# A change to a kernel

A Trainium2 kernel in Tile for eight cores. Each change is traced through the code before it is run; then its result is given, and at the end why.

## The inputs

From the reference program:

~~~python
D_MODEL = 2048
BATCH = 1
SEQ = 512
DEPTH = 1
MEM_LEN = 256
DA_HEADS = 4
DA_HEAD_DIM = 128
DA_V_DIM = 2 * DA_HEAD_DIM
RET_HEADS = 4
RET_QK_DIM = 128
RET_V_DIM = 256
MIX_WIDTH = DA_HEADS * DA_V_DIM + RET_HEADS * RET_V_DIM
COL_SIZES = (
    DA_HEADS * 2 * DA_HEAD_DIM,
    DA_HEADS * 2 * DA_HEAD_DIM,
    DA_HEADS * DA_V_DIM,
    RET_HEADS * RET_QK_DIM,
    RET_HEADS * RET_QK_DIM,
    RET_HEADS * RET_V_DIM,
    RET_HEADS * RET_V_DIM,
)
IN_COLS = sum(COL_SIZES)
XATTN_HEADS = 4
XATTN_HEAD_DIM = D_MODEL // XATTN_HEADS
D_FF = ((8 * D_MODEL + 3 * 256 - 1) // (3 * 256)) * 256
BLOCK = 128
CHUNK = 128
NORM_EPS = 1e-6
NEG_INF = -1e30
kernel_name = "hybrid_diffattn_retention_block"
_drawn_inputs = setup_float32
def setup_float32(seed: int = 0) -> dict:
    key = jax.random.key(0)
    ks = jax.random.split(key, 24)
    f32 = jnp.float32
    def w(k, shape, fan_in):
        return jax.random.normal(k, shape, f32) * fan_in ** -0.5
    def gain(k, shape):
        return 1.0 + 0.02 * jax.random.normal(k, shape, f32)
    return {
        "x": jax.random.normal(ks[0], (BATCH, SEQ, D_MODEL), f32),
        "mem": jax.random.normal(ks[1], (BATCH, MEM_LEN, D_MODEL), f32),
        "norm_mix_g": gain(ks[2], (DEPTH, D_MODEL)),
        "w_in": w(ks[3], (DEPTH, D_MODEL, IN_COLS), D_MODEL),
        "lambda_q1": 0.1 * jax.random.normal(ks[4], (DEPTH, DA_HEAD_DIM), f32),
        "lambda_k1": 0.1 * jax.random.normal(ks[5], (DEPTH, DA_HEAD_DIM), f32),
        "lambda_q2": 0.1 * jax.random.normal(ks[6], (DEPTH, DA_HEAD_DIM), f32),
        "lambda_k2": 0.1 * jax.random.normal(ks[7], (DEPTH, DA_HEAD_DIM), f32),
        "da_subln_g": gain(ks[8], (DEPTH, DA_V_DIM)),
        "w_o": w(ks[9], (DEPTH, MIX_WIDTH, D_MODEL), MIX_WIDTH),
        "norm_x_g": gain(ks[10], (DEPTH, D_MODEL)),
        "norm_mem_g": gain(ks[11], (DEPTH, D_MODEL)),
        "w_xq": w(ks[12], (DEPTH, D_MODEL, D_MODEL), D_MODEL),
        "w_xk": w(ks[13], (DEPTH, D_MODEL, D_MODEL), D_MODEL),
        "w_xv": w(ks[14], (DEPTH, D_MODEL, D_MODEL), D_MODEL),
        "w_xo": w(ks[15], (DEPTH, D_MODEL, D_MODEL), D_MODEL),
        "norm_ffn_g": gain(ks[16], (DEPTH, D_MODEL)),
        "w_gate": w(ks[17], (DEPTH, D_MODEL, D_FF), D_MODEL),
        "w_up": w(ks[18], (DEPTH, D_MODEL, D_FF), D_MODEL),
        "w_down": w(ks[19], (DEPTH, D_FF, D_MODEL), D_FF),
        "norm_f_g": gain(ks[20], (D_MODEL,)),
    }
def setup_float32(seed=0):
    import zlib
    import numpy as np
    out = dict(_drawn_inputs(seed))
    spreads = {}
    factors = {'lambda_q1': 6.996,
     'da_subln_g': 5.815,
     'norm_x_g': 8.0,
     'norm_mem_g': 8.0,
     'norm_ffn_g': 4.615,
     'norm_f_g': 2.872}
    for name, (base, spread) in spreads.items():
        noise = np.random.default_rng([zlib.crc32(name.encode()), seed]).standard_normal(out[name].shape)
        drawn = base * np.exp(spread * noise) if base else spread * noise
        out[name] = __import__('jax').numpy.asarray(drawn.astype(out[name].dtype))
    for name, factor in factors.items():
        out[name] = (out[name] * factor).astype(out[name].dtype)
    return out
def setup_inputs():
    return {k: jnp.asarray(v).astype(jnp.bfloat16) for k, v in setup_float32(0).items()}
~~~

## The kernel

This version passes the check below. Parts that the changes do not touch are left out, as marked.

~~~python
import math
import numpy as np
from concourse import mybir
import concourse.bass as bass
BF = mybir.dt.bfloat16
HF = mybir.dt.float16
F32 = mybir.dt.float32
I32 = mybir.dt.int32
ACT = mybir.ActivationFunctionType
ALU = mybir.AluOpType
AX = mybir.AxisListType
G8 = [list(range(8))]
# ... lines 13 to 51 left out
def kernel(tc, ins, outs):
    nc = tc.nc
    V, S, P, T, Q = nc.vector, nc.scalar, nc.gpsimd, nc.tensor, nc.sync
# ... lines 55 to 65 left out
    with tc.sbuf_pool(name="sb", bufs=1) as sp, tc.sbuf_pool(name="wk", bufs=2) as wp, \
# ... lines 67 to 69 left out
        def big():
            return pp.tile([128, 512], F32, name="pb", tag="b")
        def fbank():
            return pf.tile([128, 512], F32, name="pfb", tag="f")
        def small(shape, dt):
            return pq.tile(shape, dt, name="pss", tag="s")
        def collective(srcs, dsts, pats, stream=None):
            with tc.collective(replica_groups=G8, shared_outs=[d for d in dsts], sems=1, stream=stream) as cc:
                (r,) = cc.sems
                tot = 0
                for s, d, pat in zip(srcs, dsts, pats):
                    tot += cc.remote_dma_broadcast_einops(d, s, remote_sem=r, repeat=pat)
                cc.wait_inc(r, tot, acquire=[d for d in dsts])
# ... lines 83 to 86 left out
        gm = sp.tile([128, 2, 16], BF, name="gm")
# ... lines 88 to 101 left out
        idf, cst = idc[:, 0:128], idc[:, 128:136]
        load_x(0, 1)
        load_w(S, pid_a, 0, 1)
        Q.dma_start_transpose(out=gm[:, 0:1, :], in_=ins["norm_mix_g"][0].rearrange("(k p) -> k p", p=128))
# ... lines 106 to 114 left out
        for i, nm in enumerate(("lambda_q1", "lambda_k1", "lambda_q2", "lambda_k2")):
            P.dma_start(out=lamr[:, i, :], in_=ins[nm][0:1, :])
        P.dma_start(out=gsub[:], in_=ins["da_subln_g"][0].rearrange("(t p) -> p t", p=128))
        P.dma_start(out=gxb[:, 0:2], in_=ins["norm_x_g"][0].rearrange("(t p) -> p t", p=128))
        P.dma_start(out=gxb[:, 2:4], in_=ins["norm_ffn_g"][0].rearrange("(t p) -> p t", p=128))
        tabv = tab_d[bass.ds(pid * 128, 128), :]
        Q.dma_start(out=tab[:], in_=tabv[:, 0:1024])
        Q.dma_start(out=idc[:], in_=tabv[:, 1024:1160])
        memT = sp.tile([128, 16, 256], BF, name="memT", tag="G0")
        Q.dma_start_transpose(out=memT[:], in_=mem2d[:, :])
        Q.dma_start_transpose(out=gm[:, 1:2, :], in_=ins["norm_mem_g"][0].rearrange("(k p) -> k p", p=128))
        wvx = sp.tile([128, 16, 256], BF, name="wvx", tag="G1")
        Q.dma_start(out=wvx[:], in_=ins["w_xv"][0].rearrange("(k p) c -> p k c", p=128))
        wk = sp.tile([128, 16, 512], BF, name="wk", tag="D")
        wkv = ins["w_xk"][0].rearrange("(k p) c -> p k c", p=128)
        for a in (0, 8):
            Q.dma_start(out=wk[:, a:a + 8], in_=wkv[:, a:a + 8])
        WqT = sp.tile([128, 4, 2048], BF, name="WqT", tag="B")
        Q.dma_start_transpose(out=WqT[:], in_=ins["w_xq"][0])
        Q.dma_start_transpose(out=xoT[:], in_=x2d[:, bass.ds(pid * 256, 256)])
# ... lines 135 to 137 left out
        def bulk(out, in_, depth=3):
            d = Q.dma_start(out=out, in_=in_)
            if len(paced) >= depth:
                tc.add_manual_dep(d.ins, paced[-depth].ins.name, mybir.DependencyInfo(
                    mybir.DependencyClass.Sync, mybir.DependencyReason.DATA), reason="prefetch depth")
            paced.append(d)
        for dst, nm in ((wo, "w_o"), (wxo, "w_xo")):
            src = ins[nm][0].rearrange("(k p) c -> p k c", p=128)
            for a in (0, 8):
                bulk(dst[:, a:a + 8], src[:, a:a + 8])
        ones = sp.tile([128, 128], F32, name="ones")
        V.memset(ones[:], 1.0)
        mean1 = sp.tile([128, 1], BF, name="mean1")
        V.memset(mean1[:], 1.0 / 2048.0)
        gmf = sp.tile([128, 2, 16], F32, name="gmf")
        V.tensor_copy(gmf[:, 0, :], gm[:, 0, :])
        def rsqrt(out, ms, w):
            m = wp.tile([128, 4], F32, name="nm", tag="nm")
            t = wp.tile([128, 4], F32, name="nt", tag="nt")
            m, t = m[:, 0:w], t[:, 0:w]
            V.tensor_scalar(m, ms, -0.5, -0.5 * EPS, ALU.mult, ALU.add)
            yield
            V.tensor_scalar(out.bitcast(I32), m.bitcast(I32), -0.5, 519526879.0, ALU.mult, ALU.add)
            yield
            for _ in range(2):
                if w == 1:
                    V.tensor_scalar(t, out, out, m, ALU.mult, ALU.mult)
                else:
                    V.tensor_tensor(t, out, out, ALU.mult)
                    yield
                    V.tensor_tensor(t, t, m, ALU.mult)
                yield
                V.scalar_tensor_tensor(out, t, 1.5, out, ALU.add, ALU.mult)
                yield
        def run(*gens):
            gens = list(gens)
            while gens:
                for g in list(gens):
                    try:
                        next(g)
# ... lines 178 to 187 stand in the diff
        def square_group(src, width, a, n, col, first):
            sq = wp.tile([128, n, width], BF, name="sq", tag="rows", bufs=2)
            S.activation(sq[:], src[:, a:a + n, :], ACT.Square)
            m = n // 2
            while m > 1:
                V.tensor_tensor(sq[:, 0:m], sq[:, 0:m], sq[:, m:2 * m], ALU.add)
                m //= 2
            ac = acc[:, col, 0:width]
            if first:
                V.tensor_tensor(ac, sq[:, 0], sq[:, 1], ALU.add)
# ... lines 198 to 215 stand in the diff
            for s in range(4):
                T.matmul(pj[s][:], W[:, k, s * 128:(s + 1) * 128], xg[:, k, :], start=(k == 0), stop=(k == 15))
            for t in range(4):
                T.matmul(pj[4 + t // 2][:, (t % 2) * 256:(t % 2) * 256 + 256], xg[:, k, t * 128:(t + 1) * 128],
                         W[:, k, 512:768], start=(k == 0 and t % 2 == 0), stop=(k == 15), skip_group_check=True)
        scale_x(0)
        proj(0)
        scale_x(1)
        proj(1)
        for k in (2, 3):
            scale_x(k)
        for k in (2, 3):
            proj(k)
        for k in range(4, 8):
            scale_x(k)
        square_group(xT, 512, 0, 4, 0, True)
        for k in range(4, 8):
            proj(k)
        square_group(xT, 512, 4, 4, 0, False)
        for k in range(8, 16):
            scale_x(k)
        square_group(xT, 512, 8, 4, 0, False)
# ... lines 238 to 244 stand in the diff
        V.tensor_copy(gxf[:], gxb[:])
        gda = sp.tile([128, 2], F32, name="gda")
        V.tensor_scalar(gda[:], gsub[:], cst[:, 3:4], None, ALU.mult)
        ltmp = sp.tile([1, 2, 128], F32, name="ltmp")
        ldot = sp.tile([1, 4], F32, name="ldot")
        for i in range(2):
            V.tensor_tensor_reduce(out=ltmp[:, i, :], in0=lamr[:, 2 * i, :], in1=lamr[:, 2 * i + 1, :],
                                   scale=1.0, scalar=0.0, op0=ALU.mult, op1=ALU.add, accum_out=ldot[:, i:i + 1])
# ... lines 253 to 260 stand in the diff
        V.tensor_copy(coef[:, 0:1], cst[:, 0:1])
# ... lines 262 to 273 stand in the diff
        c01 = cv[:, 0:2, :]
        vv = cv[:, 2:4, :].rearrange("p a (b f) -> p (a b) f", b=2)
        Fg = sp.tile([128, 2, 512], F32, name="Fg", tag="T1")
# ... lines 277 to 283 stand in the diff
            yield
            V.tensor_tensor(k0t[:, h], pj[2][:, h], rbx[:, h], ALU.mult)
            yield
            V.scalar_tensor_tensor(q0[:, h], c01[:, 0, h], cst[:, 2:3], kr[:], ALU.mult, ALU.add)
            yield
            V.tensor_tensor(c01[:, 1, h], pj[1][:, h], rbx[:, h], ALU.mult)
            yield
        def values(hf):
            for t in range(2 * hf, 2 * hf + 2):
# ... lines 293 to 322 stand in the diff
                for k in range(16):
                    T.matmul(ps[:, 0:128], wk[:, k, c * 128:(c + 1) * 128], mg[:, k, bass.ds(jt, 128)],
                             start=(k == 0), stop=(k == 15))
                    if k % 8 == 7:
                        yield
                V.tensor_tensor(xkT[:, c, :], ps[:, 0:128], rbm[:, bass.ds(jv, 128)], ALU.mult)
        def fill_m():
            for g in range(4):
                ps = fbank()
                for d in range(4):
                    for c in range(4):
                        T.matmul(ps[:, d * 128:(d + 1) * 128], WqT[:, c, (g * 4 + d) * 128:(g * 4 + d + 1) * 128],
                                 xkT[:, c, :], start=(c == 0), stop=(c == 3))
                    if d % 2:
                        yield
                S.copy(M[:, g * 4:g * 4 + 4, :], ps[:].rearrange("p (d k) -> p d k", d=4))
        def fill_n():
            for h in range(4):
                for j in range(2):
                    ps = fbank()
                    for c in range(4):
                        T.matmul(ps[:, 0:256], xvall[:, 2 * h + c // 2, c % 2, j * 128:(j + 1) * 128],
                                 wxo[:, 4 * h + c, :], start=(c == 0), stop=(c == 3))
                    V.tensor_copy(N[:, 2 * h + j, :], ps[:, 0:256])
                    yield
# ... lines 348 to 354 stand in the diff
        mixed = [sp.tile([128, 2, 256], HF, name="mixed%d" % i) for i in range(2)]
        mixall = [sp.tile([128, 8, 2, 256], HF, name="mixall%d" % i, tag="G%d" % (2 + i)) for i in range(2)]
        hs = [dict() for _ in range(4)]
        def score(i):
            n = (i + 1) * 128
            qs = slice(i * 128, (i + 1) * 128)
            d = hs[i]
            if i < 2:
                b = small([128, 2, 256], F32)
                d["s"] = [b[:, 0, 0:n], b[:, 1, 0:n]]
            else:
                d["s"] = [big()[:, 0:n], big()[:, 0:n]]
            T.matmul(d["s"][0], q0[:, qs], k0t[:, 0:n], start=True, stop=True)
            T.matmul(d["s"][1], c01[:, 1, qs], k1t[:, 0:n], start=True, stop=True)
        def soft(i):
            n = (i + 1) * 128
            u0 = 384 - i * 128
            d = hs[i]
            st = d["st"] = wp.tile([128, 8], F32, name="st", tag="st")
            d["e"] = []
            for c in range(2):
                bt = wp.tile([128, 512], F32, name="bt", tag="bt", bufs=3)
                V.tensor_tensor_reduce(out=bt[:, 0:n], in0=d["s"][c], in1=biasT[:, u0:u0 + n], scale=-1.0,
                                       scalar=3.0e38, op0=ALU.add, op1=ALU.min, accum_out=st[:, c:c + 1])
                e = wp.tile([128, 512], HF, name="e%d" % c, tag="e%d" % c)
                S.activation(e[:, 0:n], bt[:, 0:n], ACT.Exp, bias=st[:, c:c + 1], scale=-1.0,
# ... lines 381 to 407 stand in the diff
            d = hs[i]
# ... lines 409 to 472 stand in the diff
        x2 = sp.tile([128, 2, 512], F32, name="x2", tag="T1")
        x2b = sp.tile([128, 2, 512], BF, name="x2b", tag="T5")
        def hilo(pl, o, ms, n):
            V.tensor_copy(pl[:, o:o + n], ms)
            V.tensor_tensor(pl[:, o + n:o + 2 * n], ms, pl[:, o:o + n], ALU.subtract)
        def residual(hf, banks, res, xt, gcol, name, dt):
            ts = slice(hf * 256, hf * 256 + 256)
            pl = wp.tile([128, 516], dt, name="pl" + name, tag="pl")
            sq = wp.tile([128, 2, 256], BF, name="sq" + name, tag="rows", bufs=2)
            for c in range(2):
                V.tensor_tensor(xt[:, c, ts], banks[c], res[:, c, ts], ALU.add)
                S.activation(sq[:, c, :], xt[:, c, ts], ACT.Square)
                V.tensor_scalar(pl[:, c * 256:(c + 1) * 256], xt[:, c, ts], gxf[:, gcol + c:gcol + c + 1], None, ALU.mult)
            ps = small([128, 2], F32)
            for t in range(2):
                for c in range(2):
                    T.matmul(ps[:, t:t + 1], sq[:, c, t * 128:(t + 1) * 128], mean1[:], start=(c == 0), stop=(c == 1))
            hilo(pl, 512, ps[:], 2)
            return pl
        def half_stats(every, name):
            ms = wp.tile([128, 2], F32, name="hss" + name, tag="hss")
            V.tensor_reduce(ms[:], every[:, :, 512:516].rearrange("p r (h t) -> p t r h", h=2), AX.XY, ALU.add)
            r = sp.tile([128, 2], F32, name="hr" + name)
            run(rsqrt(r[:], ms[:], 2))
            return r
        x1all = [sp.tile([128, 8, 516], HF, name="x1all%d" % i, tag=("D" if i == 0 else "G0")) for i in range(2)]
        PTall = [sp.tile([128, 8, 256], HF, name="PTall%d" % i, tag="T%d" % (2 + i)) for i in range(2)]
        x2all = [sp.tile([128, 8, 516], BF, name="x2all%d" % i, tag=("G2" if i == 0 else "G0")) for i in range(2)]
        def out_proj(hf):
            banks = [big(), big()]
            for c in range(2):
                for k in range(16):
                    T.matmul(banks[c][:, 0:256], wo[:, k, c * 128:(c + 1) * 128], mixall[hf][:, k // 2, k % 2, :],
                             start=(k == 0), stop=(k == 15))
            pl = residual(hf, [b[:, 0:256] for b in banks], xoT, x1, 0, "a", HF)
            collective([pl[:]], [x1all[hf][:]], ["R p f -> S p R f"], stream=hf)
        cs = [dict() for _ in range(2)]
        def cross_scores(hf):
            d = cs[hf]
            ps = big()[:, 0:256].rearrange("p (t k) -> p t k", t=2)
            for t in range(2):
                for k in range(16):
                    T.matmul(ps[:, t, :], x1all[hf][:, k // 2, (k % 2) * 256 + t * 128:(k % 2) * 256 + t * 128 + 128],
                             M[:, k, :], start=(k == 0), stop=(k == 15))
            r1 = half_stats(x1all[hf], "a%d" % hf)
# ... lines 518 to 521 left out
            nm = sp.tile([128, 2], F32, name="nm%d" % hf)
            V.tensor_reduce(nm[:], ps, AX.X, ALU.max)
            V.tensor_tensor(sm[:, 0, :], nm[:], rs[:, 1, :], ALU.mult)
            E = d["E"] = wp.tile([128, 2, 128], F32, name="E%d" % hf, tag="f1k", bufs=4)
            for t in range(2):
                S.activation(E[:, t, :], ps[:, t, :], ACT.Exp, bias=sm[:, 0, t:t + 1], scale=rs[:, 0, t:t + 1],
                             accum_out=sm[:, 1, t:t + 1])
            d["all"] = sp.tile([128, 8, 4], F32, name="small_all%d" % hf)
            collective([sm[:].rearrange("p a t -> p (a t)")], [d["all"][:]], ["R p f -> S p R f"], stream=hf)
        def cross_merge(hf):
            d = cs[hf]
            pr = sp.tile([128, 2, 4], F32, name="pr%d" % hf)
            V.tensor_copy(pr[:], d["all"][:, bass.ds(pairv, 2), :])
            mn = sp.tile([128, 2], F32, name="mn%d" % hf)
            V.tensor_tensor(mn[:], pr[:, 0, 0:2], pr[:, 1, 0:2], ALU.min)
            dm = sp.tile([128, 3, 2], F32, name="dm%d" % hf)
            for j in range(2):
                V.tensor_tensor(dm[:, j, :], mn[:], pr[:, j, 0:2], ALU.subtract)
            V.tensor_tensor(dm[:, 2, :], mn[:], d["sm"][:, 0, :], ALU.subtract)
            em = sp.tile([128, 3, 2], F32, name="em%d" % hf)
            S.activation(em[:], dm[:], ACT.Exp)
            V.tensor_tensor(em[:, 0:2, :], em[:, 0:2, :], pr[:, :, 2:4], ALU.mult)
            V.tensor_tensor(em[:, 0, :], em[:, 0, :], em[:, 1, :], ALU.add)
            V.reciprocal(em[:, 0, :], em[:, 0, :])
            V.tensor_tensor(em[:, 2, :], em[:, 2, :], em[:, 0, :], ALU.mult)
            Pn = sp.tile([128, 2, 128], HF, name="Pn%d" % hf)
            pt = small([128, 2, 128], HF)
            for t in range(2):
                V.tensor_scalar(Pn[:, t, :], d["E"][:, t, :], em[:, 2, t:t + 1], None, ALU.mult)
                T.transpose(pt[:, t, :], Pn[:, t, :], idh[:])
            PT = sp.tile([128, 2, 128], HF, name="PT%d" % hf)
            V.tensor_copy(PT[:], pt[:])
            collective([PT[:].rearrange("p t f -> p (t f)")], [PTall[hf][:]], ["R p f -> S p R f"], stream=hf)
        def cross_out(hf):
            ts = slice(hf * 256, hf * 256 + 256)
            banks = [big(), big()]
            for c in range(2):
                for k in range(8):
                    T.matmul(banks[c][:, 0:256], N[:, k, c * 128:(c + 1) * 128], PTall[hf][:, k, :],
                             start=(k == 0), stop=(k == 7))
            pl = residual(hf, [b[:, 0:256] for b in banks], x1, x2, 2, "b", BF)
# ... lines 563 to 578 stand in the diff
        wdB = sp.tile([128, 12, 256], BF, name="wdB", tag="G1")
        def wd(k):
            return wdA[:, k, :] if k < 32 else wdB[:, k - 32, :]
        wdv = ins["w_down"][0].rearrange("(r q) c -> r q c", q=704)
# ... lines 583 to 596 stand in the diff
        hall = [[haD[:, 0], haD[:, 1], hC[:, 0:2048].rearrange("p (r c f) -> p r c f", r=8, c=1)],
                [hC[:, 4096:8192].rearrange("p (r c f) -> p r c f", r=8, c=2), hG[:],
                 hC[:, 2048:4096].rearrange("p (r c f) -> p r c f", r=8, c=1)]]
        hst = [sp.tile([64, 8, 256], BF, name="hst%d" % i, tag="G3") for i in range(2)]
        hpkt = sp.tile([128, 2, 4, 256], BF, name="hpkt", tag="N")
        rb2t = sp.tile([128, 2, 256], F32, name="rb2t", tag="QK")
        hpk = [hpkt[:, 0], hpkt[:, 1]]
# ... lines 604 to 650 stand in the diff
            tq = slice(t * 128, (t + 1) * 128)
            ps = big()
            for r in range(8):
                for c in range(5):
                    lhs = hall[hf][c // 2][:, r, c % 2, tq]
                    T.matmul(ps[:, 0:256], lhs, wd(r * 5 + c), start=(r == 0 and c == 0), stop=False)
            for c in range(2):
                T.matmul(ps[:, c * 128:(c + 1) * 128], x2b[:, c, tt * 128:(tt + 1) * 128], idh[:],
                         start=False, stop=False, skip_group_check=True)
# ... lines 660 to 666 stand in the diff
            hilo(pl, 256, fs[:], 1)
            x3[tt] = wp.tile([128, 8, 258], BF, name="x3", tag="rows", bufs=2)
            collective([pl[:]], [x3[tt][:]], ["R p f -> S p R f"], stream=t)
        def store(tt):
            ss = wp.tile([128, 2], F32, name="fss", tag="fss")
            V.tensor_reduce(ss[:, 0:1], x3[tt][:, :, 256:258], AX.XY, ALU.add)
            run(rsqrt(ss[:, 1:2], ss[:, 0:1], 1))
            ot = sp.tile([128, 8, 256], BF, name="ot", tag="T0")
            dst = outs[0][0][tt * 128:(tt + 1) * 128, :].rearrange("p (r f) -> p r f", r=8)
            for a in (0, 4):
# ... lines 677 to 682 stand in the diff
        store(1)
        down(3)
        store(2)
        store(3)
~~~

## The check

Each version is built for the chip and then run in the instruction-level simulator with its race detector on. The run must end, and the outputs must be finite and agree with the reference within bounds. A version can fail by a data race, a semaphore race, a deadlock, NaN or inf, wrong values, a read of memory that it has not written, or a refusal by the build. The simulator fills memory that was never written with NaN and refuses most reads of bytes that still belong to an earlier tile. Tile gives a tile its slot at its first write; tiles of one tag take their slots in the order in which the code first writes them, while other ready work may be reordered; a deadlock over slots is found when the kernel is built. The race detector takes semaphore waits and drains, with what follows from them, as order. Queue order serves between TensorE's matmuls and transposes, except in the row-tile case below; on another engine it does not order a compute instruction's write after an earlier compute instruction's read, whatever the distance. It also counts as data races, when nothing orders them, two engines on one PSUM bank and 32-partition quadrant, reads included; two matmuls from different row tiles of one tiling mode into one bank and quadrant; and two Pool instructions in which different Q7 cores both read or both write the same 16 partitions, the cores being counted from each operand's start partition. A wait on an engine's compute instruction covers its earlier compute instructions. Most reads of SBUF or PSUM bytes last written under another tensor's name are refused, padding included.

## Change 1, to the kernel above

~~~diff
--- before.py
+++ after.py
@@ -178,10 +178,11 @@
                     except StopIteration:
                         gens.remove(g)
         def bcast(out, r, n, bank):
+            dg = wp.tile([128, 4, 128], F32, name="dg", tag="bt", bufs=3)
+            V.tensor_tensor(dg[:, 0:n], idf.unsqueeze(1).to_broadcast([128, n, 128]),
+                            r.unsqueeze(2).to_broadcast([128, n, 128]), ALU.mult)
             for t in range(n):
-                dg = wp.tile([128, 128], F32, name="dg", tag="f1k", bufs=4)
-                S.activation(dg[:], idf, ACT.Copy, scale=r[:, t:t + 1])
-                T.matmul(bank[:, t * 128:(t + 1) * 128], ones[:], dg[:], start=True, stop=True)
+                T.matmul(bank[:, t * 128:(t + 1) * 128], ones[:], dg[:, t], start=True, stop=True)
             S.copy(out, bank)
         pj = [big() for _ in range(4)] + [fbank() for _ in range(2)]
         acc = sp.tile([128, 2, 512], F32, name="acc", tag="T0")
@@ -198,18 +199,19 @@
             else:
                 V.tensor_tensor(ac, ac, sq[:, 0], ALU.add)
                 V.tensor_tensor(ac, ac, sq[:, 1], ALU.add)
-        def token_rms(width, col, name):
+        def token_mean(width, col):
             n = width // 128
             ps = small([128, n], F32)
             for t in range(n):
                 T.matmul(ps[:, t:t + 1], acc[:, col, t * 128:(t + 1) * 128], ones[:, 0:1], start=True, stop=True)
+            return ps
+        def token_rms(ps, width, name):
+            n = width // 128
             ms = sp.tile([128, n], F32, name="ms" + name)
             V.tensor_scalar(ms[:], ps[:], 1.0 / 2048.0, None, ALU.mult)
             r = sp.tile([128, n], F32, name="r" + name)
             run(rsqrt(r[:], ms[:], n))
-            rb = sp.tile([128, width], F32, name="rb" + name, tag=("T5" if width == 512 else "rbm"))
-            bcast(rb[:], r, n, small([128, width], F32)[:])
-            return r, rb
+            return r
         def scale_x(k):
             V.tensor_scalar(xg[:, k, :], xT[:, k, :], gmf[:, 0, k:k + 1], None, ALU.mult)
         def proj(k):
@@ -238,7 +240,8 @@
         for k in range(8, 12):
             proj(k)
         square_group(xT, 512, 12, 4, 0, False)
-        rx, rbx = token_rms(512, 0, "x")
+        proj(12)
+        rx = token_rms(token_mean(512, 0), 512, "x")
         idh = sp.tile([128, 128], HF, name="idh")
         V.tensor_copy(idh[:], idf)
         gxf = sp.tile([128, 4], F32, name="gxf")
@@ -253,8 +256,7 @@
         S.activation(ldot[:, 2:4], ldot[:, 0:2], ACT.Exp)
         lam1 = sp.tile([1, 1], F32, name="lam1")
         V.scalar_tensor_tensor(lam1[:], ldot[:, 2:3], LAM_INIT, ldot[:, 3:4], ALU.add, ALU.subtract)
-        for k in range(12, 14):
-            proj(k)
+        proj(13)
         lps = small([128, 1], F32)
         T.matmul(lps[:], ones[0:1, :], lam1[:], start=True, stop=True)
         coef = sp.tile([128, 2], F32, name="coef")
@@ -262,12 +264,15 @@
         V.tensor_scalar(coef[:, 1:2], lps[:], cst[:, 4:5], None, ALU.mult)
         for k in range(14, 16):
             proj(k)
+        rbx = sp.tile([128, 512], F32, name="rbx", tag="T5")
+        bcast(rbx[:], rx, 4, small([128, 512], F32)[:])
         mg = memT[:].bitcast(HF)
-        V.tensor_copy(gmf[:, 1, :], gm[:, 1, :])
+        P.tensor_copy(gmf[:, 1, :], gm[:, 1, :])
+        msq = [wp.tile([128, 8, 256], BF, name="msq%d" % g, tag="rows", bufs=2) for g in range(2)]
         for g in range(2):
-            square_group(memT, 256, g * 8, 8, 1, g == 0)
+            P.tensor_tensor(msq[g][:], memT[:, g * 8:g * 8 + 8, :], memT[:, g * 8:g * 8 + 8, :], ALU.mult)
             for k in range(g * 8, g * 8 + 8):
-                V.tensor_scalar(mg[:, k, :], memT[:, k, :], gmf[:, 1, k:k + 1], None, ALU.mult)
+                P.tensor_scalar(mg[:, k, :], memT[:, k, :], gmf[:, 1, k:k + 1], None, ALU.mult)
         qk = sp.tile([128, 3, 512], HF, name="qk", tag="QK")
         q0, k0t, k1t = qk[:, 0], qk[:, 1], qk[:, 2]
         cv = sp.tile([128, 4, 512], HF, name="cv", tag="T3")
@@ -277,7 +282,7 @@
         def evacuate(hf):
             h = slice(hf * 256, hf * 256 + 256)
             V.scalar_tensor_tensor(k1t[:, h], pj[3][:, h], 128 ** -0.5, rbx[:, h], ALU.mult, ALU.mult)
-            kr = wp.tile([128, 256], HF, name="kr", tag="kr", bufs=1)
+            kr = wp.tile([128, 256], HF, name="kr", tag="on")
             S.activation(kr[:], k1t[:, h], ACT.Copy, scale=cst[:, 1:2])
             yield
             V.tensor_tensor(c01[:, 0, h], pj[0][:, h], rbx[:, h], ALU.mult)
@@ -293,30 +298,45 @@
                 S.activation(vv[:, t, :], pj[4 + t // 2][:, (t % 2) * 256:(t % 2) * 256 + 256], ACT.Copy,
                              scale=rx[:, t:t + 1])
                 yield
-        def gates(hf):
+        ths = [None, None]
+        def gate_tanh(hf):
+            th = ths[hf] = wp.tile([128, 2, 256], HF, name="th", tag="th", bufs=1)
+            S.activation(th[:], c01[:, :, hf * 256:hf * 256 + 256], ACT.Tanh, scale=0.5)
+        def gate_mul(hf):
             h = slice(hf * 256, hf * 256 + 256)
-            th = wp.tile([128, 2, 256], HF, name="th", tag="th", bufs=1)
-            S.activation(th[:], c01[:, :, h], ACT.Tanh, scale=0.5)
-            yield
-            V.scalar_tensor_tensor(th[:], th[:], 1.0, c01[:, :, h], ALU.add, ALU.mult)
-            yield
-            for c in range(2):
-                S.activation(Fg[:, c, h], th[:, c, :], ACT.Identity, scale=cst[:, 5:6], bias=gda[:, c:c + 1])
-                yield
+            V.scalar_tensor_tensor(ths[hf][:], ths[hf][:], 1.0, c01[:, :, h], ALU.add, ALU.mult)
+            for c in range(2):
+                S.activation(Fg[:, c, h], ths[hf][:, c, :], ACT.Identity, scale=cst[:, 5:6], bias=gda[:, c:c + 1])
         xvT = sp.tile([128, 2, 256], BF, name="xvT")
         xvall = sp.tile([128, 8, 2, 256], BF, name="xvall", tag="G1")
         xkT = sp.tile([128, 4, 128], HF, name="xkT")
         M = sp.tile([128, 16, 128], HF, name="M", tag="M")
         N = sp.tile([128, 8, 256], BF, name="N", tag="N")
-        rbm = None
+        rbm = sp.tile([128, 256], F32, name="rbm")
+        def fill_rm():
+            ps = small([128, 2], F32)
+            for g in range(2):
+                for k in range(8):
+                    for t in range(2):
+                        T.matmul(ps[:, t:t + 1], msq[g][:, k, t * 128:(t + 1) * 128], mean1[:],
+                                 start=(g == 0 and k == 0 and t == 0), stop=(g == 1 and k == 7), skip_group_check=True)
+                yield
+            rm = sp.tile([128, 2], F32, name="rm")
+            msm = sp.tile([128, 2], F32, name="msm")
+            V.tensor_copy(msm[:], ps[:])
+            run(rsqrt(rm[:], msm[:], 2))
+            bcast(rbm[:], rm, 2, small([128, 256], F32)[:])
+            yield
         def fill_xv():
-            for c in range(2):
-                ps = fbank()
+            banks = [fbank(), fbank()]
+            for c in range(2):
                 for k in range(16):
-                    T.matmul(ps[:, 0:256], wvx[:, k, c * 128:(c + 1) * 128], mg[:, k, :], start=(k == 0), stop=(k == 15))
+                    T.matmul(banks[c][:, 0:256], wvx[:, k, c * 128:(c + 1) * 128], mg[:, k, :], start=(k == 0), stop=(k == 15))
                     if k % 4 == 3:
                         yield
-                V.tensor_tensor(xvT[:, c, :], ps[:, 0:256], rbm[:], ALU.mult)
+            yield from fill_rm()
+            for c in range(2):
+                V.tensor_tensor(xvT[:, c, :], banks[c][:, 0:256], rbm[:], ALU.mult)
         def fill_xk():
             for c in range(4):
                 ps = fbank()
@@ -348,7 +368,15 @@
         def chain(*gens):
             for g in gens:
                 yield from g
-        fillers = chain(fill_xv(), fill_xk(), fill_m(), fill_n())
+        done = set()
+        def mark(name):
+            done.add(name)
+            return
+            yield
+        fillers = chain(fill_xv(), mark("xv"), fill_xk(), fill_m(), mark("m"), fill_n(), mark("n"))
+        def fill_to(name):
+            while name not in done:
+                next(fillers, None)
         def fill(n):
             for _ in range(n):
                 next(fillers, None)
@@ -381,27 +409,28 @@
                              accum_out=st[:, 4 + c:5 + c])
                 d["e"].append(e)
                 yield
-            td = d["td"] = wp.tile([128, 512], F32, name="td", tag="bt", bufs=3)
+            td = d["td"] = wp.tile([128, 512], HF, name="td", tag="A")
             V.tensor_tensor(td[:, 0:n], d["s"][0], decT[:, u0:u0 + n], ALU.mult)
             yield
         def combine(i):
-            n = (i + 1) * 128
             d = hs[i]
-            st, td = d["st"], d["td"]
+            st = d["st"]
             V.reciprocal(st[:, 6:8], st[:, 4:6])
             yield
             V.tensor_tensor(st[:, 6:8], st[:, 6:8], coef[:], ALU.mult)
             yield
-            V.scalar_tensor_tensor(td[:, 0:n], d["e"][1][:, 0:n], st[:, 7:8], td[:, 0:n], ALU.mult, ALU.add)
-            yield
-            A = d["A"] = wp.tile([128, 512], HF, name="A", tag="A")
-            V.scalar_tensor_tensor(A[:, 0:n], d["e"][0][:, 0:n], st[:, 6:7], td[:, 0:n], ALU.mult, ALU.add)
-            yield
+            dg = d["dg"] = wp.tile([128, 2, 128], HF, name="dgh", tag="dgh")
+            for c in range(2):
+                V.tensor_scalar(dg[:, c], idh[:], st[:, 6 + c:7 + c], None, ALU.mult)
+                yield
         def flip(i):
             d = hs[i]
-            pt = d["pt"] = small([128, 4, 128], HF)
+            pt = small([128, 4, 128], F32)
             for b in range(i + 1):
-                T.transpose(pt[:, b, :], d["A"][:, b * 128:(b + 1) * 128], idh[:])
+                bs = slice(b * 128, (b + 1) * 128)
+                T.matmul(pt[:, b, :], d["td"][:, bs], idh[:], start=True, stop=False)
+                for c in range(2):
+                    T.matmul(pt[:, b, :], d["e"][c][:, bs], d["dg"][:, c], start=False, stop=(c == 1))
             AT = d["AT"] = wp.tile([128, 4, 128], HF, name="AT", tag="AT")
             S.copy(AT[:, 0:i + 1, :], pt[:, 0:i + 1, :])
         def weigh(i):
@@ -409,64 +438,76 @@
             op = d["op"] = big()
             for b in range(i + 1):
                 T.matmul(op[:, 0:256], d["AT"][:, b, :], vv[:, b, :], start=(b == 0), stop=(b == i))
-            jk = wp.tile([128, 256], BF, name="jk", tag="jk")
+            jk = wp.tile([128, 256], BF, name="jk", tag="jk", bufs=1)
             d["so"] = wp.tile([128, 2], F32, name="so", tag="so")
             S.activation(jk[:], op[:, 0:256], ACT.Square, scale=1.0 / 16.0, accum_out=d["so"][:, 0:1])
         def normal(i):
             so = hs[i]["so"]
             return rsqrt(so[:, 1:2], so[:, 0:1], 1)
-        def finish(i):
+        def finish_on(i):
             d = hs[i]
-            on = wp.tile([128, 256], HF, name="on", tag="on")
+            on = d["on"] = wp.tile([128, 256], HF, name="on", tag="on")
             S.activation(on[:], d["op"][:, 0:256], ACT.Copy, scale=d["so"][:, 1:2])
+        def finish_mix(i):
+            on = hs[i]["on"]
             pm = small([128, 2, 128], HF)
             for c in range(2):
                 T.transpose(pm[:, c, :], on[:, c * 128:(c + 1) * 128], idh[:])
             V.tensor_tensor(mixed[i // 2][:, :, (i % 2) * 128:(i % 2) * 128 + 128], pm[:],
                             Fg[:, :, i * 128:(i + 1) * 128], ALU.mult)
+        def heads_out(hf):
+            collective([mixed[hf][:]], [mixall[hf][:]], ["R p c f -> S p R c f"], stream=hf)
         run(evacuate(0), values(0))
         score(0)
         score(1)
-        run(soft(0), gates(0))
-        run(combine(0), soft(1), evacuate(1))
-        rm, rbm = token_rms(256, 1, "m")
+        run(soft(0))
+        gate_tanh(0)
+        run(soft(1), combine(0))
         flip(0)
-        run(combine(1), values(1))
-        fill(1)
+        run(evacuate(1))
         score(2)
-        fill(1)
+        run(combine(1))
         weigh(0)
         flip(1)
-        run(normal(0), soft(2), gates(1))
-        fill(1)
-        finish(0)
+        run(values(1))
+        run(soft(2), normal(0))
+        finish_on(0)
         weigh(1)
         score(3)
+        run(combine(2))
+        gate_mul(0)
+        fill(1)
+        finish_mix(0)
+        run(soft(3), normal(1))
+        flip(2)
+        finish_on(1)
+        gate_tanh(1)
+        weigh(2)
+        fill(1)
+        run(combine(3), normal(2))
+        finish_mix(1)
+        heads_out(0)
+        flip(3)
+        gate_mul(1)
+        finish_on(2)
+        fill(1)
+        weigh(3)
+        finish_mix(2)
+        fill(1)
+        run(normal(3))
+        finish_on(3)
         fill(2)
-        run(combine(2), normal(1), soft(3))
-        finish(1)
-        collective([mixed[0][:]], [mixall[0][:]], ["R p c f -> S p R c f"], stream=0)
-        flip(2)
-        fill(2)
-        weigh(2)
-        run(normal(2), combine(3))
-        fill(2)
-        flip(3)
-        finish(2)
-        fill(2)
-        weigh(3)
-        run(normal(3))
-        fill(3)
-        finish(3)
-        collective([mixed[1][:]], [mixall[1][:]], ["R p c f -> S p R c f"], stream=1)
-        fill(6)
+        finish_mix(3)
+        heads_out(1)
+        fill(8)
+        fill_to("xv")
         collective([xvT[:]], [xvall[:]], ["R p c f -> S p R c f"])
         wgt = sp.tile([128, 16, 704], BF, name="wgt", tag="A")
         wup = sp.tile([128, 16, 704], BF, name="wup", tag="U")
         wgu = [wgt, wup]
-        for a in range(0, 16, 4):
+        for a in range(0, 16, 2):
             for i, nm in enumerate(("w_gate", "w_up")):
-                bulk(wgu[i][:, a:a + 4, :], ins[nm][0].rearrange("(k p) c -> p k c", p=128)[:, a:a + 4, :])
+                bulk(wgu[i][:, a:a + 2, :], ins[nm][0].rearrange("(k p) c -> p k c", p=128)[:, a:a + 2, :])
         gfb = sp.tile([128, 256], BF, name="gfb")
         Q.dma_start(out=gfb[:], in_=ins["norm_f_g"][:].partition_broadcast(128))
         x1 = sp.tile([128, 2, 512], F32, name="x1", tag="T0")
@@ -563,16 +604,16 @@
             collective([pl[:]], [x2all[hf][:]], ["R p f -> S p R f"], stream=hf)
             V.tensor_copy(x2b[:, :, ts], x2[:, :, ts])
         out_proj(0)
-        fill(4)
+        fill(2)
         out_proj(1)
-        fill(2)
+        fill_to("m")
         cross_scores(0)
         fill(4)
+        cross_merge(0)
         cross_scores(1)
         fill(4)
-        cross_merge(0)
         cross_merge(1)
-        fill(20)
+        fill_to("n")
         cross_out(0)
         cross_out(1)
         wdA = sp.tile([128, 32, 256], BF, name="wdA", tag="B")
@@ -583,14 +624,14 @@
         for r in range(8):
             src = wdv[r, 0:640, :].rearrange("(t p) c -> p t c", p=128)
             if r < 6:
-                Q.dma_start(out=wdA[:, r * 5:r * 5 + 5, :], in_=src)
+                bulk(out=wdA[:, r * 5:r * 5 + 5, :], in_=src)
             elif r == 6:
-                Q.dma_start(out=wdA[:, 30:32, :], in_=src[:, 0:2, :])
-                Q.dma_start(out=wdB[:, 0:3, :], in_=src[:, 2:5, :])
+                bulk(out=wdA[:, 30:32, :], in_=src[:, 0:2, :])
+                bulk(out=wdB[:, 0:3, :], in_=src[:, 2:5, :])
             else:
-                Q.dma_start(out=wdB[:, 3:8, :], in_=src)
+                bulk(out=wdB[:, 3:8, :], in_=src)
         for r in range(8):
-            Q.dma_start(out=wdB[(r % 2) * 64:(r % 2) * 64 + 64, 8 + r // 2, :], in_=wdv[r, 640:704, :])
+            bulk(out=wdB[(r % 2) * 64:(r % 2) * 64 + 64, 8 + r // 2, :], in_=wdv[r, 640:704, :])
         haD = sp.tile([128, 2, 8, 2, 256], BF, name="haD", tag="D")
         hC = sp.tile([128, 8192], BF, name="hC", tag="C")
         hG = sp.tile([128, 8, 2, 256], BF, name="hG", tag="G2")
@@ -604,47 +645,52 @@
         wgx = sp.tile([128, 16, 128], BF, name="wgx", tag="M")
         for i in range(2):
             P.tensor_copy(wgx[:, :, i * 64:(i + 1) * 64], wgu[i][:, :, 640:704])
-        for hf in range(2):
-            r2 = half_stats(x2all[hf], "b%d" % hf)
+        hid = [[wp.tile([128, 2, 256], BF, name="hid0", tag="hid", bufs=3), wp.tile([128, 2, 256], BF, name="hid1", tag="hid", bufs=3),
+                wp.tile([128, 1, 256], BF, name="hidc", tag="hidc")] for _ in range(2)]
+        hid2 = [wp.tile([64, 256], BF, name="hid2", tag="hid2") for _ in range(2)]
+        def row_norm(hf):
+            bcast(rb2t[:, hf], half_stats(x2all[hf], "b%d" % hf), 2, small([128, 256], F32)[:])
+        def xk(hf, k):
+            return x2all[hf][:, k // 2, (k % 2) * 256:(k % 2) * 256 + 256]
+        def swiglu(pg, pu, rg, ru, n, dst):
+            gs = wp.tile([n, 256], F32, name="gs", tag="f1k", bufs=4)
+            us = wp.tile([n, 256], F32, name="us", tag="f1k", bufs=4)
+            sg = wp.tile([n, 256], F32, name="sg", tag="f1k", bufs=4)
+            V.tensor_tensor(gs[:], pg, rg, ALU.mult)
+            S.activation(sg[:], gs[:], ACT.Tanh, scale=0.5)
+            V.scalar_tensor_tensor(us[:], pu, 0.5, ru, ALU.mult, ALU.mult)
+            V.scalar_tensor_tensor(sg[:], sg[:], 1.0, gs[:], ALU.add, ALU.mult)
+            V.tensor_tensor(dst, sg[:], us[:], ALU.mult)
+        def hidden(hf, t):
+            banks = [big(), big()]
+            for i in range(2):
+                for k in range(16):
+                    T.matmul(banks[i][:, 0:256], wgu[i][:, k, t * 128:(t + 1) * 128], xk(hf, k), start=(k == 0), stop=(k == 15))
+            if hf == 0 and t == 0:
+                row_norm(0)
+            if hf == 0 and t == 3:
+                row_norm(1)
             rb2 = rb2t[:, hf]
-            bcast(rb2, r2, 2, small([128, 256], F32)[:])
-            hid = [wp.tile([128, 2, 256], BF, name="hid0", tag="hid", bufs=3), wp.tile([128, 2, 256], BF, name="hid1", tag="hid", bufs=3),
-                   wp.tile([128, 1, 256], BF, name="hidc", tag="hidc")]
-            hid2 = wp.tile([64, 256], BF, name="hid2", tag="hid2")
-            def xk(k):
-                return x2all[hf][:, k // 2, (k % 2) * 256:(k % 2) * 256 + 256]
-            for t in range(5):
-                pg, pu = big(), big()
-                for k in range(16):
-                    T.matmul(pg[:, 0:256], wgu[0][:, k, t * 128:(t + 1) * 128], xk(k), start=(k == 0), stop=(k == 15))
-                for k in range(16):
-                    T.matmul(pu[:, 0:256], wgu[1][:, k, t * 128:(t + 1) * 128], xk(k), start=(k == 0), stop=(k == 15))
-                gs = wp.tile([128, 256], F32, name="gs", tag="f1k", bufs=4)
-                us = wp.tile([128, 256], F32, name="us", tag="f1k", bufs=4)
-                V.tensor_tensor(gs[:], pg[:, 0:256], rb2, ALU.mult)
-                V.scalar_tensor_tensor(us[:], pu[:, 0:256], 0.5, rb2, ALU.mult, ALU.mult)
-                sg = wp.tile([128, 256], F32, name="sg", tag="f1k", bufs=4)
-                S.activation(sg[:], gs[:], ACT.Tanh, scale=0.5)
-                V.scalar_tensor_tensor(sg[:], sg[:], 1.0, gs[:], ALU.add, ALU.mult)
-                dst = hid[t // 2][:, t % 2, :]
-                V.tensor_tensor(dst, sg[:], us[:], ALU.mult)
-                if t == 1 or t == 3:
-                    collective([hid[t // 2][:]], [hall[hf][t // 2]], ["R p c f -> S p R c f"])
+            swiglu(banks[0][:, 0:256], banks[1][:, 0:256], rb2, rb2, 128, hid[hf][t // 2][:, t % 2, :])
+            if t == 1 or t == 3:
+                collective([hid[hf][t // 2][:]], [hall[hf][t // 2]], ["R p c f -> S p R c f"])
+        def hidden_last(hf):
             ph = big()
             for k in range(16):
-                T.matmul(ph[:, 0:256], wgx[:, k, :], xk(k), start=(k == 0), stop=(k == 15))
-            gs = wp.tile([64, 256], F32, name="gs2", tag="f1k", bufs=4)
-            us = wp.tile([64, 256], F32, name="us2", tag="f1k", bufs=4)
-            V.tensor_tensor(gs[:], ph[0:64, 0:256], rb2[0:64, :], ALU.mult)
-            V.scalar_tensor_tensor(us[:], ph[64:128, 0:256], 0.5, rb2[64:128, :], ALU.mult, ALU.mult)
-            sg = wp.tile([64, 256], F32, name="sg2", tag="f1k", bufs=4)
-            S.activation(sg[:], gs[:], ACT.Tanh, scale=0.5)
-            V.scalar_tensor_tensor(gs[:], sg[:], 1.0, gs[:], ALU.add, ALU.mult)
-            V.tensor_tensor(hid2[:], gs[:], us[:], ALU.mult)
-            collective([hid[2][:], hid2[:]], [hall[hf][2], hst[hf][:]], ["R p c f -> S p R c f", "R p f -> S p R f"])
+                T.matmul(ph[:, 0:256], wgx[:, k, :], xk(hf, k), start=(k == 0), stop=(k == 15))
+            rb2 = rb2t[:, hf]
+            swiglu(ph[0:64, 0:256], ph[64:128, 0:256], rb2[0:64, :], rb2[64:128, :], 64, hid2[hf][:])
+            collective([hid[hf][2][:], hid2[hf][:]], [hall[hf][2], hst[hf][:]], ["R p c f -> S p R c f", "R p f -> S p R f"])
+        def repack(hf):
             for e in range(2):
-                V.tensor_copy(hpk[hf][e * 64:(e + 1) * 64],
-                              hst[hf][:].rearrange("p (i e) f -> p i e f", e=2)[:, :, e, :])
+                S.copy(hpk[hf][e * 64:(e + 1) * 64],
+                       hst[hf][:].rearrange("p (i e) f -> p i e f", e=2)[:, :, e, :])
+        for hf in range(2):
+            for t in range(5):
+                hidden(hf, t)
+                if hf == 1 and t == 1:
+                    repack(0)
+            hidden_last(hf)
         x3 = [None] * 4
         def down(tt):
             hf, t = tt // 2, tt % 2
@@ -660,7 +706,7 @@
             for i in range(4):
                 T.matmul(ps[:, 0:256], hpk[hf][:, i, tq], wd(40 + i), start=False, stop=(i == 3))
             pl = wp.tile([128, 258], BF, name="plf", tag="plf")
-            jk = wp.tile([128, 256], BF, name="jkf", tag="jk")
+            jk = wp.tile([128, 256], BF, name="jkf", tag="jk", bufs=1)
             fs = wp.tile([128, 1], F32, name="fs", tag="fs")
             S.activation(jk[:], ps[:, 0:256], ACT.Square, scale=2048 ** -0.5, accum_out=fs[:])
             V.tensor_tensor(pl[:, 0:256], ps[:, 0:256], gfb[:], ALU.mult)
@@ -677,6 +723,7 @@
                 V.tensor_scalar(ot[:, a:a + 4], x3[tt][:, a:a + 4, 0:256], ss[:, 1:2], None, ALU.mult)
                 Q.dma_start(out=dst[:, a:a + 4], in_=ot[:, a:a + 4])
         down(0)
+        repack(1)
         down(1)
         store(0)
         down(2)
~~~

### Trace

1. Hunks in order.
 - `bcast`: one VectorE product builds all diagonals in `dg` [128,4,128] F32, tag "bt"; it was n ScalarE copies in "f1k".
 - `token_rms` splits into `token_mean` (PSUM "s") and the rsqrt; proj(12) moves; `rbx` (tag T5) is made after proj(15).
 - The memory squares and scaling go to Pool, `msq` in tag "rows".
 - `kr` joins tag "on"; the gates split into `gate_tanh`/`gate_mul`; `rbm` is made inside the fillers by `fill_rm`; `fill_xv` holds two "f" banks.
 - `mark`/`fill_to` are new. `td` becomes HF in tag "A"; `combine` builds diagonals "dgh"; `flip` accumulates three matmuls in PSUM.
 - The head schedule is rewritten; wgt/wup come in 2-row pieces; the wd loads go through `bulk`; the cross order changes.
 - The hidden phase is split into functions; `repack` goes to ScalarE; "jk" has bufs=1.

2. `bcast`. `idf.unsqueeze(1)` broadcasts the identity over n, and `r.unsqueeze(2)` broadcasts each token's value along columns, so `dg[p,t,f] = I[p,f]*r[p,t]`. Ones times `dg[:, t]` gives r along the free dim, as before. Both inputs are in SBUF and start at partition 0. n is 4 for rx and 2 for rm and half_stats. "bt" slots are already 2048 B. `r` is a tile, not `r[:]`; whether a tile has `unsqueeze` stands on unseen code.

3. `proj` runs k = 0..11, 12, 13, 14, 15, each once, so start at 0 and stop at 15 hold. `token_mean` comes after the last `square_group`, so `acc` is complete. `rbx` is written before `evacuate(0)` reads it.

4. Pool. `P.tensor_tensor(msq[g]...)` reads memT rows g*8..g*8+7; `P.tensor_scalar(mg[:, k, :], memT[:, k, :], ...)` then overwrites those rows. Does anything order that write after the read? Both are accesses to the tile memT, `mg` being only its bitcast, and Tile tracks write-after-read per tile. Every operand is in SBUF from partition 0, so each core meets only its own partitions. The scalar `gmf[:, 1, k:k+1]` is written by the Pool copy just above. No operand is in PSUM, which Pool could not reach.

5. `fill_rm`. The bank of `ps` sees start only at g=0,k=0,t=0. The Trainium skill's PSUM page says such a matmul clears the bits of the whole bank, so t=1 at k=0 finds its column clear and overwrites; the remaining ones add. The last k=7 of g=1 stops both columns. The sum over 16 chunks times 1/2048 is the mean square, and `rsqrt` adds EPS. `msq` is [128,8,256] BF = 4096 B, no larger than x3 in "rows" (4128 B). `residual` next needs "rows" after `fill_rm` has been traced.

6. The filler count. `fill_xv` yields 4+4, `fill_rm` 2+1: eleven. The calls before `fill_to("xv")` are 1+1+1+1+2+8 = 14. Trips 7 to 14 lie in `fill(8)`, so `fill_rm` (9 to 11) runs without another "s" tile between, and `ps` is read into `msm` before `bcast` takes its bank. Trip 12 writes xvT, marks "xv" and enters `fill_xk`. `mark` returns before its yield, so it is a generator that costs no trip. The two "f" banks are first written after `values(1)` has read pj[5].

7. The same count raises a question: at `out_proj(0)` the trips stand at 14, which is c=1, k=7 of `fill_xk`. wk (tag "D") and mg (tag "G0") still have readers to come, while `x1all[0]` has tag "D" and `x1all[1]` tag "G0". Does that lock? The collective's write into x1all[0] must wait until wk is released, after all of wk's accessors. Those accessors are fill_xk's matmuls; they need wk, mg and an "f" bank, which is freed by the product with rbm. None needs x1all, and their engines' work ahead, out_proj(1)'s matmuls and residual, needs none either. The first consumer of x1all is `cross_scores(0)`, traced after `fill_to("m")`. Ready work may be reordered, so wk is drained and the slot then passes on. This is late, but it is no cycle on the printed lines. How the collective's own body is scheduled is not printed.

8. `flip`. `td.T @ idh` gives td transposed; `e.T @ dg[:, c]` gives e transposed with column q scaled by st[q,6+c]; the sum is the former A transposed. The groups run start (td), middle (e0), stop (e1) before the next b. b=1's start clears the bits of the bank but not the data of b=0, which is finished. pt is [128,4,128] F32 = 2048 B, one bank. All operands are HF; A was HF already, so the range of td is no new threat.

9. Slots of two in the head schedule. "A", "e0", "e1": soft(2) needs flip(0), soft(3) needs flip(1), both earlier. "dgh": combine(2) after flip(0), combine(3) after flip(1). "AT": flip(2) after weigh(0), flip(3) after weigh(1). "on": kr0, kr1, on0..on3; finish_mix(0) precedes finish_on(2), finish_mix(1) precedes finish_on(3). "th", one slot: gate_mul(0) precedes gate_tanh(1). "st" and "so": each i-2 is consumed first. "b": score(3) comes after soft(2) and finish_on(0); weigh(2) after soft(3) and finish_on(1).

10. Written before read: score(2) follows evacuate(1); weigh(2) follows values(1); finish_mix(0) and finish_mix(2) follow gate_mul(0) and gate_mul(1), which write Fg. normal(i) always follows weigh(i). Each lookup finds its producer.

11. Space: "dgh" adds 2*512 B, while the dropped "kr" tag and the second "jk" slot give back 512 B each. The net is zero; other tags keep their maxima.

12. Loads: `bulk(out=..., in_=...)` matches the parameter names, and each waits for the third bulk before it. wdA (tag "B") follows WqT, whose readers end at "m"; wdB (tag "G1") follows xvall, whose readers end at "n", which `fill_to("n")` has passed.

13. Hidden phase. `row_norm(0)` comes before the first `rb2t` read; `row_norm(1)` at hf=0,t=3 needs only x2all[1], sent earlier. "hid" has three slots: hid[1][1], the fourth in write order, follows hid[0][0]'s collective. In `swiglu`, "f1k" is first written gs, sg, us; the fifth tile needs the first gs, already read. The 64-row form reads ph[64:128] with rb2[64:128], as before.

14. `repack`. hst[0] and hst[1] share the single slot G3. repack(0) is traced at hf=1,t=1, before hidden_last(1) writes hst[1]; repack(1) follows down(0), which reads only hpk[0], and precedes down(2). ScalarE reads and writes SBUF; a start-partition shift from 0 to 64 is one the Trainium skill does not forbid for it, and VectorE made the same one.

15. `cross_merge(0)` before `cross_scores(1)` reads only hf=0 tiles, and all cores share the order, with streams kept per half.

16. Weighing: no certain fault was found. The riskiest new access is x1all[0]'s write into slot D with wk's readers still to come; `T.matmul(ps[:, 0:128], wk[:, k, ...], mg[:, k, ...])` closes it, since it depends on nothing behind that write. Left over are the tile method in `bcast` and the collective's scheduling. The forecast is a pass.

Verdict before the run: it passes the check (chance of passing: 77 in 100).

### Result

The version passed the check.

## Why change 1 passed

A near version read memory that it had not written, or went out of bounds:

~~~text
concourse.bass_interp.WorkerFailure: Worker process crashed during simulation: 1 (exit code 1), 3 (exit code 1), 4 (exit code 1), 5 (exit code 1), 6 (exit code 1), 8 (exit code 1)
Worker 1 raised RuntimeError: Attempt to read data for sbuf tensor M_432 (id: 50) accessed memory that's uninitialized
(The other workers' errors are in this exception's `raised`, and on stderr.)
~~~

From that version to this one:

~~~diff
--- before.py
+++ after.py
@@ -369,5 +369,13 @@
             for g in gens:
                 yield from g
-        fillers = chain(fill_xv(), fill_xk(), fill_m(), fill_n())
+        done = set()
+        def mark(name):
+            done.add(name)
+            return
+            yield
+        fillers = chain(fill_xv(), mark("xv"), fill_xk(), fill_m(), mark("m"), fill_n(), mark("n"))
+        def fill_to(name):
+            while name not in done:
+                next(fillers, None)
         def fill(n):
             for _ in range(n):
@@ -492,5 +500,6 @@
         finish_mix(3)
         heads_out(1)
-        fill(12)
+        fill(8)
+        fill_to("xv")
         collective([xvT[:]], [xvall[:]], ["R p c f -> S p R c f"])
         wgt = sp.tile([128, 16, 704], BF, name="wgt", tag="A")
@@ -598,5 +607,5 @@
         fill(2)
         out_proj(1)
-        fill(6)
+        fill_to("m")
         cross_scores(0)
         fill(4)
@@ -605,5 +614,5 @@
         fill(4)
         cross_merge(1)
-        fill(20)
+        fill_to("n")
         cross_out(0)
         cross_out(1)
~~~

The easiest place to break is the point where `cross_scores(0)` reads all of `M`: `M` is written by generators advanced by hand-counted calls. `fill_rm` put 3 yields into the chain, so the yields up to the end of `fill_m` are 8 + 3 + 8 + 8 = 27. The last `S.copy(M[:, g * 4:g * 4 + 4, :], ...)` therefore runs on advance 28.

The near version gave 1+1+1+1+2+12 = 18, then 2, then 6: 26 advances. That stops in g = 3 after d = 1, with `M[:, 12:16, :]` unwritten, while `M[:, k, :]` is read up to k = 15. The message names `M_432` as uninitialized, and these lines account for it.

The passing version replaces `fill(6)` by `fill_to("m")`. `mark("m")` stands behind `fill_m` in the chain, so the loop ends only once the last copy is traced. From 14 + 2 = 16 it makes 12 advances and reaches 28. The rule comes from the message and the check: memory must be written before it is read, and a generator's code does not exist until it is advanced. In the kernel before the change the chain had 24 yields up to the same point and 20 + 4 + 2 = 26 advances, one more than the 25 needed.

On a chip. No chip run of this version is shown, and a pass in the simulator leaves that open.

The trace in hindsight. The forecast was right. Step 6 came nearest to deciding it: its count of 11 yields and 14 advances is correct, as are "xv" on advance 12 and the free `mark`. It stopped there. No step counted the advances to the last write of `M`, and step 10's list of first writes omits `M`, so the risk that broke the near version was closed only by implication, through the words on "m" in steps 7 and 12.

Step 2 rested on an unseen tile method, steps 7 and 9 on unprinted collective scheduling and PSUM pool sizes; the pass settles that these build and run.

To carry over. When a change adds yields to a generator chain advanced by fixed counts, recount the advances to the last write of every tile the chain produces, and compare with the point of its first full read.
